# A change to a kernel

A Trainium2 kernel in raw Bass. Each change is traced through the code before it is run; then its result is given, and at the end why.

## The inputs

From the reference program:

~~~python
D_MODEL = 1024
BATCH = 1
SEQ = 1024
DEPTH = 1
GRID_W = 64
MEM_TOKENS = 256
MLSTM_HEADS = 4
MLSTM_QK_DIM = 64
MLSTM_V_DIM = 128
MLSTM_CHUNK = 64
MLSTM_CONV = 5
NA_HEADS = 8
NA_HEAD_DIM = 32
NA_WIN_ROWS = 8
NA_WIN_COLS = 16
MEM_HEADS = 4
MEM_HEAD_DIM = 64
N_BRANCH = 3
D_FF = 4 * D_MODEL
EPS = 1e-6
MLSTM_QK_W = MLSTM_HEADS * MLSTM_QK_DIM
MLSTM_V_W = MLSTM_HEADS * MLSTM_V_DIM
NA_W = NA_HEADS * NA_HEAD_DIM
MEM_W = MEM_HEADS * MEM_HEAD_DIM
IN_SPLITS = (2 * MLSTM_QK_W, MLSTM_V_W, MLSTM_V_W, 2 * MLSTM_HEADS, 2 * MLSTM_HEADS,
             3 * NA_W, MEM_W, N_BRANCH * D_MODEL)
D_IN = sum(IN_SPLITS)
A_DK = 128
A_DV = 128
A_HEADS = D_MODEL // (2 * A_DV)
CONV_K = 4
B_DK = 128
B_DV = 128
B_HEADS = D_MODEL // (2 * B_DV)
ROPE_BASE = 10000.0
CHUNK = 64
N_GROUPS = 8
EXPERTS_PER_GROUP = 8
N_EXPERTS = N_GROUPS * EXPERTS_PER_GROUP
TOP_K = 2
D_EXPERT = 256
A_QK = A_HEADS * A_DK
A_V = A_HEADS * A_DV
A_CONV = 2 * A_QK + A_V
B_QK = B_HEADS * B_DK
def setup_inputs(seed=0):
    out = dict(first_inputs(seed))
    for name, value in second_inputs(seed + 1).items():
        if name != "x":
            out[name + "_2"] = value
    return out
def setup_inputs(seed=0):
    import zlib
    import numpy as np
    out = dict(_drawn_inputs(seed))
    spreads = {}
    factors = {'conv_b': 4.02,
     'b_igate': 8.0,
     'g_na_q': 4.163,
     'g_na_k': 4.412,
     'rpb': 4.382,
     'g_mem': 4.277,
     'g_mem_q': 4.787,
     'g_mem_k': 6.107,
     'attn_norm_2': 3.197,
     'norm_a_2': 6.521,
     'norm_b_2': 8.0,
     'ffn_norm_2': 4.17,
     'final_norm_2': 2.868}
    for name, (base, spread) in spreads.items():
        noise = np.random.default_rng([zlib.crc32(name.encode()), seed]).standard_normal(out[name].shape)
        drawn = base * np.exp(spread * noise) if base else spread * noise
        out[name] = jnp.asarray(drawn.astype(out[name].dtype))
    for name, factor in factors.items():
        out[name] = (out[name] * factor).astype(out[name].dtype)
    return out
~~~

## The kernel

This version passes the check below. Parts that the changes do not touch are left out, as marked.

~~~python
from contextlib import ExitStack
import numpy as np
import concourse.bass as bass
from concourse import mybir
ALU = mybir.AluOpType
ACT = mybir.ActivationFunctionType
AX = mybir.AxisListType
F32 = mybir.dt.float32
I32 = mybir.dt.int32
U32 = mybir.dt.uint32
F32R = mybir.dt.float32r
P = 128
BANK = 512
D = 1024
S = 1024
KT = D // P
TT = S // P
MEM = 256
EPS = 1e-6
D_FF = 4096
M_HEADS, M_QK, M_V, M_CONV = 4, 64, 128, 5
NA_HEADS, NA_HD, GRID_W, WIN_R, WIN_C = 8, 32, 64, 8, 16
MEM_HEADS, MEM_HD = 4, 64
# ... lines 24 to 30 left out
        self.sem = ctx.enter_context(nc.semaphore(name))
# ... lines 32 to 41 left out
class Chip:
    def __init__(self, nc, ctx, io):
        self.nc, self.io, self.ctx = nc, io, ctx
        self.psum = ctx.enter_context(nc.psum_tensor("banks", [P, 8, BANK], F32))
        self.raw = ctx.enter_context(nc.sbuf_tensor("raw_weights", [P, KT, HALF], F32))
# ... lines 47 to 56 left out
    def bank(self, i, n=BANK, parts=P):
        return self.psum[0:parts, i, 0:n]
    def sb(self, mem, name, shape, dt=F32):
        return mem.enter_context(self.nc.sbuf_tensor(name, shape, dt))
    def sem(self, mem, name):
        return mem.enter_context(self.nc.semaphore(name))
# ... lines 63 to 102 left out
C_QK, C_V, C_O, C_NAQK, C_NAV, C_MEMKV = range(6)
# ... lines 104 to 132 left out
        def _(sp):
            load(sp, sizes[0::2])
        @block.scalar
        def _(act):
            load(act, sizes[1::2])
            act.wait_ge(c.consts_landed, 16 * c.n_consts)
# ... lines 139 to 154 left out
        normed = c.sem(mem, name + "_normed")
        transposed = c.sem(mem, name + "_transposed")
        copied = c.sem(mem, name + "_copied")
# ... lines 158 to 169 left out
        block = mem.enter_context(nc.Block())
# ... lines 171 to 187 left out
        def _(act):
            for i in range(n):
                x_there(act, i)
                if i >= 2:
                    act.wait_ge(squared, i - 1)
                nc.scalar.activation(junk[:, i % 2, :], tile(i), ACT.Square, accum_out=ss[:, i:i + 1]).then_inc(squared, 1)
        @block.gpsimd
        def _(pl):
            pool.then_wait(pl, nc.gpsimd.memset(half[:, :], -0.5))
            for i in range(n):
                pl.wait_ge(squared, i + 1)
                pool.then_wait(pl, nc.gpsimd.tensor_scalar(ms[:, i:i + 1], ss[:, i:i + 1], 1.0 / D, EPS, ALU.mult, ALU.add))
                nc.gpsimd.tensor_tensor(rstd[:, i:i + 1], ms[:, i:i + 1], half[:, :], ALU.pow).then_inc(rstd_ready, 1)
# ... lines 201 to 253 left out
        last = pe.matmul(out, acts[:, k, m * P:(m + 1) * P], w[:, k, :], start=(k == 0), stop=(k == kt - 1))
    return last
def mm_channels(pe, out, acts, t0, nt, w, c0, kt=KT):
    for k in range(kt):
        last = pe.matmul(out, w[:, k, c0:c0 + P], acts[:, k, t0:t0 + nt], start=(k == 0), stop=(k == kt - 1))
    return last
PASSES = ((0, 0), (0, 1), (1, 0))
def split_tokens(pe, bank, acts, pair, w, kt=KT):
# ... lines 262 to 268 left out
def split_channels(pe, out, acts, t0, nt, w, c0, kt=KT):
# ... lines 270 to 274 left out
def mlstm_inputs(c, hT, qk_raw, qkT, v_sb, og, row):
    nc = c.nc
    PAD = M_CONV // 2
# ... lines 278 to 281 left out
        copied = c.sem(mem, "in1_copied")
# ... lines 283 to 291 left out
        block = mem.enter_context(nc.Block())
        I, X, T1, DCUM, A, M = range(6)
        @block.sync
        def _(sp):
            c.load_chunks(sp, C_O + 1 + RING)
# ... lines 297 to 387 left out
def mlstm(c, qk_raw, qkT, v_sb, og, m_row, Pt, row, q_wide):
    nc = c.nc
    PAD = M_CONV // 2
    with ExitStack() as mem:
# ... lines 392 to 403 left out
        q_widened = c.sem(mem, "ml_q_widened")
# ... lines 405 to 407 left out
        exp_done = c.sem(mem, "ml_exp_done")
# ... lines 409 to 411 left out
        out_there = c.sem(mem, "ml_out_there")
        out_taken = c.sem(mem, "ml_out_taken")
# ... lines 414 to 418 left out
        I, X, T1, DCUM, A, M = range(6)
# ... lines 420 to 428 left out
        block = mem.enter_context(nc.Block())
# ... lines 430 to 533 left out
        def _(act):
            act.wait_ge(cols_copied, 1)
            def squares(h):
                for t in range(TT):
# ... lines 538 to 540 left out
                    s_act.done(nc.scalar.activation(junk[:, :], hs[:, t // 2, t % 2, h * M_V:(h + 1) * M_V], ACT.Square,
                                                    accum_out=ss[:, i:i + 1]))
# ... lines 543 to 559 left out
        def _(pl):
            s_pool.done(nc.gpsimd.memset(q_wide, 0.0))
            s_pool.then_wait(pl, nc.gpsimd.memset(half[:, :], -0.5))
            def widen(h):
                hp = M_QK * (h % 2)
# ... lines 565 to 569 left out
            for h in range(M_HEADS):
                for j in range(TT):
# ... lines 572 to 576 left out
                    at = w_at(1, j, j)
# ... lines 578 to 580 left out
                    at = w_at(0, j, j)
# ... lines 582 to 586 left out
def attention_inputs(c, hT, memT, naT, v_na, qmT, kmT, v_mem):
    nc = c.nc
    units = [(C_NAQK, hT, m, 512, NA_HD, naT, 0) for m in range(TT)]
# ... lines 590 to 593 left out
    with ExitStack() as mem:
# ... lines 595 to 605 left out
        normed = c.sem(mem, "at_normed")
        turned = c.sem(mem, "at_turned")
        turned_copied = c.sem(mem, "at_turned_copied")
        block = mem.enter_context(nc.Block())
        @block.sync
        def _(sp):
            c.load_chunks(sp, C_BRANCH + 1)
        @block.tensor
        def _(pe):
            def turn(i):
                w = units[i][3]
                pe.wait_ge(normed, i + 1)
                if i >= 2:
                    pe.wait_ge(turned_copied, i - 1)
# ... lines 620 to 622 left out
                last.then_inc(turned, 1)
# ... lines 624 to 634 left out
        def _(act):
            for i, (j, _, m, w, *_) in enumerate(units):
# ... lines 637 to 639 left out
                if i >= NR:
                    act.wait_ge(turned, i - NR + 1)
# ... lines 642 to 650 left out
        def _(pl):
            pool.then_wait(pl, nc.gpsimd.memset(half[:, :], -0.5))
            for i, (_, _, _, w, hd, *_) in enumerate(units):
                g = w // hd
                pl.wait_ge(summed, i + 1)
                pool.then_wait(pl, nc.gpsimd.tensor_scalar(ms[:, i, 0:g], ss[:, i, 0:g], 1.0 / hd, EPS, ALU.mult, ALU.add))
                nc.gpsimd.tensor_tensor(rstd[:, i, 0:g], ms[:, i, 0:g], half[:, :].to_broadcast([P, g]), ALU.pow).then_inc(rstd_ready, 1)
        @block.vector
        def _(dve):
            def copy(i):
                _, _, m, w, _, dst, gain = units[i]
                dve.wait_ge(turned, i + 1)
                nb = w // P
                nc.vector.tensor_tensor(dst[:, 0:nb, m * P:(m + 1) * P],
                                        c.bank(NB + i % 2)[:, 0:w].rearrange("p (a b) -> p a b", a=nb),
                                        c.k["g_heads"][:, gain:gain + nb].unsqueeze(2).to_broadcast([P, nb, P]),
                                        ALU.mult).then_inc(turned_copied, 1)
            for i, (j, _, m, w, hd, *_) in enumerate(units):
                g = w // hd
                dve.wait_ge(taken, i + 1)
                nc.vector.tensor_reduce(ss[:, i, 0:g], sq[:, i % NR, 0:w].rearrange("p (g d) -> p g d", d=hd),
                                        AX.X, ALU.add).then_inc(summed, 1)
                if i >= 2:
                    copy(i - 2)
                dve.wait_ge(rstd_ready, i + 1)
                for lo, hi, q in ((0, 256, j != C_MEMKV), (256, 512, False)):
                    if lo < w:
                        v = raw[:, i % NR, lo:hi].rearrange("p (g d) -> p g d", d=hd)
                        r = rstd[:, i, lo // hd:hi // hd].unsqueeze(2).to_broadcast([P, 256 // hd, hd])
                        ins = nc.vector.scalar_tensor_tensor(v, v, hd ** -0.5 if q else 1.0, r, ALU.mult, ALU.mult)
# ... lines 681 to 918 stand in the diff
    NB = 4
    with ExitStack() as mem:
        turned = c.sem(mem, name + "_turned")
        copied = c.sem(mem, name + "_copied")
        upper_taken = c.sem(mem, name + "_upper_taken")
        block = mem.enter_context(nc.Block())
        @block.tensor
        def _(pe):
            for i, (src, dst, m, w) in enumerate(units):
                if i >= NB:
                    pe.wait_ge(copied, i - NB + 1)
                for k in range(w // P):
                    last = nc.tensor.transpose(c.bank(i % NB)[:, k * P:(k + 1) * P], src[:, m, k * P:(k + 1) * P], c.k["ident"][:, :])
                last.then_inc(turned, 1)
        @block.vector
        def _(dve):
            for i, (src, dst, m, w) in enumerate(units):
                dve.wait_ge(turned, i + 1)
                to = dst[:, 0:w // P, m * P:(m + 1) * P]
                b = c.bank(i % NB)[:, 0:w].rearrange("p (a b) -> p a b", b=P)
                if upper is None:
                    nc.vector.tensor_copy(to, b).then_inc(copied, 1)
                else:
# ... lines 942 to 944 left out
                    take_lower(nc.vector, to, b, up).then_inc(copied, 1)
def gated_branches(c, whole, hT, branches, yT):
# ... lines 947 to 949 left out
    with ExitStack() as mem:
# ... lines 951 to 961 left out
        block = mem.enter_context(nc.Block())
# ... lines 963 to 989 left out
        def _(act):
            for i in range(len(parts)):
                act.wait_ge(gate_there, i + 1)
                if i % 4 == 3:
                    act.sem_inc(c.used, 1)
                if i >= 3:
                    act.wait_ge(multiplied, i - 2)
                nc.scalar.activation(gate[:, i % 3, :], c.bank(i % NB), ACT.Sigmoid).then_inc(gate_done, 1)
        @block.vector
        def _(dve):
# ... lines 1000 to 1004 left out
            for i, (n, b, ch, th) in enumerate(parts):
# ... lines 1006 to 1008 left out
                dst = y if b == 0 else prod[:, i % 2, :]
                if n_added >= 2:
                    dve.wait_ge(added, n_added - 1)
                nc.vector.tensor_tensor(dst, gate[:, i % 3, :], c.bank(NB + i % NB), ALU.mult).then_inc(multiplied, 1)
# ... lines 1013 to 1028 left out
        block = mem.enter_context(nc.Block())
        @block.sync
        def _(sp):
            if first_load is not None:
                sp.dma_start(x_sb[:, :, :], first_load.rearrange("(t p) n -> p t n", p=P)).then_inc(x_there, 16)
            c.load_chunks(sp, load_to)
# ... lines 1035 to 1072 left out
        block = mem.enter_context(nc.Block())
        QUARTERS = D_FF // D
        @block.sync
        def _(sp):
            c.load_chunks(sp, C_IN2 + 2)
# ... lines 1078 to 1138 left out
        block = mem.enter_context(nc.Block())
        @block.sync
        def _(sp):
            sp.dma_start(dram.rearrange("(t p) n -> p t n", p=P), sb_ap).then_inc(stored, 16)
            sp.wait_ge(stored, 16)
def delta_inputs(c, hT, qkv, gate, small, ss, conv):
    nc = c.nc
    PAD = A_CONV_K - 1
# ... lines 1147 to 1150 left out
        zeroed = c.sem(mem, "di_zeroed")
# ... lines 1152 to 1155 left out
        copied = c.sem(mem, "di_copied")
# ... lines 1157 to 1159 left out
        turned = c.sem(mem, "di_turned")
        turned_copied = c.sem(mem, "di_turned_copied")
        squared = c.sem(mem, "di_squared")
        junk = c.sb(mem, "di_junk", [P, G_DIM])
        block = mem.enter_context(nc.Block())
        NB = 4
        @block.sync
        def _(sp):
            c.load_chunks(sp, C_IN2 + 9)
# ... lines 1169 to 1211 left out
                last = nc.tensor.transpose(c.bank(g % NB)[:, m * 8:(m + 1) * 8], small_T[:, m * P:(m + 1) * P], c.k["ident"][0:8, 0:8])
# ... lines 1213 to 1261 left out
            def copy(ch):
                for g in range(2):
                    b = 2 * ch + g
                    dve.wait_ge(turned, b + 1)
                    nc.vector.tensor_copy(qkv[:, 4 * g:4 * g + 4, ch * P:(ch + 1) * P],
                                          c.bank(NB + b % 4).rearrange("p (a b) -> p a b", a=4)).then_inc(turned_copied, 1)
# ... lines 1268 to 1302 left out
GROUPS = 2
GW = 2 * G_DIM
def delta_rule(c, qkv, o, small, ss, scratch):
    nc = c.nc
    H, C = A_HEADS, TT
    with ExitStack() as mem:
# ... lines 1309 to 1312 left out
        qd, decT, attnT, AT, M, X, T, U = (scratch[:, i, :] for i in range(8))
# ... lines 1314 to 1327 left out
        A = Steps(nc, mem, "dr_act_steps")
# ... lines 1329 to 1334 left out
        block = mem.enter_context(nc.Block())
# ... lines 1336 to 1361 left out
                        last = nc.tensor.transpose(head(c.bank(i), h), head(src, h), c.k["ident"][:, :])
# ... lines 1363 to 1377 left out
                        last = nc.tensor.transpose(head(c.bank(2 + gr), h), head(cols(U, gr), h), c.k["ident"][:, :])
# ... lines 1379 to 1556 left out
def retention_inputs(c, hT, q, k, v, gate, tables):
# ... lines 1558 to 1560 left out
    GROUPS = TT // 2
# ... lines 1562 to 1566 left out
        turned = c.sem(mem, "ri_rotated")
        V = Steps(nc, mem, "ri_dve_steps")
        block = mem.enter_context(nc.Block())
        def place(t, i):
            n, m = i // GROUPS % 2, i % GROUPS
            return t[:, 2 * m:2 * m + 2, n * HALF:(n + 1) * HALF]
        def bank(i):
            return c.bank(i % NB).rearrange("p (t n) -> p t n", t=2)
        @block.sync
        def _(sp):
            sp.dma_start(cos[:, :, :], c.io["t_cos"]).then_inc(tables_there, 16)
            sp.dma_start(sin[:, :, :], c.io["t_sin"]).then_inc(tables_there, 16)
            c.load_chunks(sp, C_OUT2 + 1)
        @block.tensor
        def _(pe):
            for i in range(8 * GROUPS):
                j = C_IN2 + 8 + i // GROUPS
                if i % GROUPS == 0:
                    c.wait_split(pe, j)
                if i >= NB:
                    pe.wait_ge(taken, i - NB + 1)
                split_tokens(nc.tensor, c.bank(i % NB), hT, i % GROUPS, c.parts(j)).then_inc(product, 1)
# ... lines 1589 to 1633 left out
        def _(act):
            act.wait_ge(taken, 6 * GROUPS)
            for i in range(6 * GROUPS, 8 * GROUPS):
                act.wait_ge(product, i + 1)
                chunk_used(act, i)
                nc.scalar.activation(place(gate, i), bank(i), ACT.Silu).then_inc(taken, 1)
# ... lines 1640 to 1657 left out
        block = mem.enter_context(nc.Block())
        @block.sync
        def _(sp):
            sp.dma_start(decay[:, :, :], c.io["t_decay"]).then_inc(s["decay"], 16)
# ... lines 1662 to 1684 left out
                        last = nc.tensor.transpose(head(c.bank(i), h), head(src[:, m, :], h), c.k["ident"][:, :])
# ... lines 1686 to 1724 left out
            def finish(m):
                dve.wait_ge(s["ors"], m + 1)
                for h in range(H):
                    ins = nc.vector.scalar_tensor_tensor(head(o[:, m, :], h), head(c.bank(4 + m % 2), h), ors[:, m, h:h + 1],
                                                         head(o[:, m, :], h), ALU.mult, ALU.mult)
                ins.then_inc(s["o_done"], 1)
# ... lines 1731 to 1760 left out
        io = self.c.io
        pick = slice(expert, expert + 1) if isinstance(expert, int) else bass.ds(expert, 1)
        for dst, w in ((self.gate, "w_gate_2"), (self.up, "w_up_2")):
# ... lines 1764 to 1767 left out
        src = self.c.io["w_down_2"][pick, :, :].rearrange("e (k p) n -> p (e k) n", p=P)
# ... lines 1769 to 1772 left out
def route(c, hT, experts, weights, of_token, to_pick, overflow):
    nc = c.nc
    with ExitStack() as mem:
        def t(name, *shape, dt=F32):
            return c.sb(mem, "ro_" + name, [P, *shape], dt)
        E, NG, PG = N_EXPERTS, N_GROUPS, PER_GROUP
# ... lines 1779 to 1786 left out
        M = t("M", TT, E)
# ... lines 1788 to 1790 left out
        rank, place, place2, slotf = (t(n, TT, 2) for n in ("rank", "place", "place2", "slotf"))
# ... lines 1792 to 1812 left out
        block = mem.enter_context(nc.Block())
        @block.sync
        def _(sp):
            sp.wait_ge(logits_there, 2)
            experts.load(sp, 0, 0)
# ... lines 1818 to 1839 left out
            nc.tensor.matmul(c.bank(6)[0:1, 0:P], ovexp[:, :], c.k["ident"][:, :], start=True, stop=True).then_inc(ovrow_there, 1)
# ... lines 1841 to 1948 left out
        at = c.sb(mem, "ex_at", [P, 2], U32)
# ... lines 1950 to 1959 left out
        turned = c.sem(mem, "ex_x_turned")
# ... lines 1961 to 1972 left out
        block = mem.enter_context(nc.Block())
# ... lines 1974 to 2053 left out
            def turn(p, q, n):
                if later(p):
                    pe.wait_ge(xT_ready, p * 2)
                pe.wait_ge(x_there[q], n * 16 + 16)
                pe.sem_inc(passed_pe, 1)
                for k in range(KT):
                    last = nc.tensor.transpose(c.bank(k // 4)[:, k % 4 * P:(k % 4 + 1) * P], xg[:, q, k * P:(k + 1) * P], c.k["ident"][:, :])
                last.then_inc(turned, 1)
# ... lines 2062 to 2070 left out
                    last = nc.tensor.transpose(c.bank(3)[:, f * P:(f + 1) * P], h[:, f * P:(f + 1) * P], c.k["ident"][:, :])
# ... lines 2072 to 2151 left out
def combine(c, x_sb, y_rows, weights, out):
    nc = c.nc
    with ExitStack() as mem:
# ... lines 2155 to 2164 left out
        normed = c.sem(mem, "co_normed")
        stored = c.sem(mem, "co_stored")
        block = mem.enter_context(nc.Block())
        @block.gpsimd
        def _(pl):
            G.then_wait(pl, nc.gpsimd.memset(half[:, :], -0.5))
            for m in range(TT):
                pl.wait_ge(squared, m + 1)
                G.then_wait(pl, nc.gpsimd.tensor_scalar(rstd[:, m:m + 1], ss[:, m:m + 1], 1.0 / D, EPS, ALU.mult, ALU.add))
                nc.gpsimd.tensor_tensor(rstd[:, m:m + 1], rstd[:, m:m + 1], half[:, :], ALU.pow).then_inc(rstd_ready, 1)
        @block.vector
        def _(dve):
            def norm(m):
                dve.wait_ge(rstd_ready, m + 1)
                x = x_sb[:, m, :]
                nc.vector.scalar_tensor_tensor(x, x, rstd[:, m:m + 1], c.k["final_norm"][:, :], ALU.mult, ALU.mult).then_inc(normed, 1)
# ... lines 2181 to 2191 left out
        def _(act):
            for m in range(TT):
                act.wait_ge(summed, 2 * m + 2)
                if m >= 2:
                    act.wait_ge(squared, m - 1)
                nc.scalar.activation(junk[:, m % 2, :], x_sb[:, m, :], ACT.Square, accum_out=ss[:, m:m + 1]).then_inc(squared, 1)
        @block.sync
        def _(sp):
            for m in range(TT):
                sp.dma_start(g[:, m, :, :], y_rows[2 * m * P:2 * (m + 1) * P, :].rearrange("(p k) n -> p k n", k=2)).then_inc(rows_there[m], 16)
            for m in range(TT):
                sp.wait_ge(normed, m + 1)
                sp.dma_start(out[0, m * P:(m + 1) * P, :], x_sb[:, m, :]).then_inc(stored, 16)
            sp.wait_ge(stored, 16 * TT)
# ... lines 2206 to 2210 left out
        def _(pl):
            start = 0
            for i in range(1, len(ids) + 1):
                if i == len(ids) or ids[i] != ids[i - 1] + 1:
                    pl.sem_clear(range(ids[start], ids[i - 1] + 1))
                    start = i
def build(nc, io, out):
    with ExitStack() as ctx:
# ... lines 2219 to 2222 left out
        flat = x_sb[:, :, :].rearrange("p t n -> p (t n)")
# ... lines 2224 to 2228 left out
        hnT = flat[:, 4 * S:6 * S].rearrange("p (k n) -> p k n", k=2)
        hcT = flat[:, 6 * S:8 * S].rearrange("p (k n) -> p k n", k=2)
        with ExitStack() as b1:
            hT = c.sb(b1, "hT", [P, KT, S])
            with ExitStack() as rg:
                c.ring = c.sb(rg, "weight_ring", [P, RING, KT, BANK])
                with ExitStack() as ml:
# ... lines 2236 to 2239 left out
                    tiles += [(mem_rows[i * P:(i + 1) * P, :], c.k["g_mem"], memT, i * P) for i in range(MEM // P)]
                    norm_transpose(c, "n1", tiles, RING, source="dram")
                    qk_raw = c.sb(ml, "qk_raw", [P, 4, S + M_CONV - 1])
                    v_sb = c.sb(ml, "v_m", [P, TT, M_HEADS, M_V + 1])
                    og = c.sb(ml, "og", [P, TT, BANK])
                    m_row = c.sb(ml, "ml_m_row", [8, S])
                    Pt = c.sb(ml, "ml_weights", [P, TT * (TT + 1) * P])
                    def row(i):
                        return m_row[:, :] if i == 5 else Pt[0:8, i * S:(i + 1) * S]
                    mlstm_inputs(c, hT, qk_raw, hmT, v_sb, og, row)
                    mlstm(c, qk_raw, hmT, v_sb, og, m_row, Pt, row, hcT)
                with ExitStack() as at:
                    load_consts(c, at, [("g_heads", [P, 8])])
                    naT = c.sb(at, "naT", [P, 4, S])
                    v_na = c.sb(at, "v_na", [P, TT, 256])
# ... lines 2255 to 2267 stand in the diff
        parts = ctx.enter_context(ExitStack())
        h_parts = part_places(parts, "2")
        with ExitStack() as n2:
            load_consts(c, n2, [("g_ffn_row", [P, D])])
            tiles = [(x_sb[:, i, :], c.k["g_ffn_row"][:, :], h_parts[1], i * P) for i in range(TT)]
            norm_transpose(c, "n2", tiles, 0, upper=h_parts[0], then_split=C_FFN)
        with ExitStack() as ff:
            u_parts = [c.sb(ff, "uT_" + part, [P, KT, S])[:, :, :] for part in ("upper", "lower")]
            ffn(c, h_parts, x_sb, u_parts)
        recycle_semaphores(c)
        second = ctx.enter_context(ExitStack())
        load_consts(c, second, [
# ... lines 2280 to 2296 left out
        with ExitStack() as rt:
            q, k, v = (c.sb(rt, "rt_" + n, [P, TT, BANK]) for n in "qkv")
            with ExitStack() as tb:
                tables = c.sb(tb, "t_cos", [P, TT, P]), c.sb(tb, "t_sin", [P, TT, P])
# ... lines 2301 to 2367 left out
    return np.ascontiguousarray(np.asarray(g).reshape(tiles, P).T)
def rows(g):
    g = np.asarray(g).reshape(1, -1)
    return np.ascontiguousarray(np.repeat(g, P, axis=0))
def head_gains(a):
    names = ("g_na_q", "g_na_k", "g_mem_q", "g_mem_k")
# ... lines 2374 to 2398 stand in the diff
    from concourse.bass_utils import run_bass_kernel_spmd
    a = {k: np.asarray(v) for k, v in inputs.items()}
    arrays = host_constants()
    for name in ("x", "mem"):
        arrays[name] = a[name]
    for name in ("w_in", "w_proj_mlstm", "w_proj_na", "w_mem_kv", "w_proj_mem", "w_out", "w_up", "w_down",
# ... lines 2405 to 2434 left out
    feeds, io = {}, {}
    for name, v in arrays.items():
        v = np.ascontiguousarray(v)
        feeds["in_" + name] = v
        io[name] = nc.dram_tensor("in_" + name, v.shape, mybir.dt.from_np(v.dtype), kind="ExternalInput").ap()
# ... lines 2440 to 2443 left out
~~~

## The check

Each version is built for the chip and then run in the instruction-level simulator with its race detector on. The run must end, and the outputs must be finite and agree with the reference within bounds. A version can fail by a data race, a semaphore race, a deadlock, NaN or inf, wrong values, a read of memory that it has not written, or a refusal by the build. The simulator fills memory that was never written with NaN and refuses most reads of bytes that still belong to an earlier tile.

## Change 1, to the kernel above

~~~diff
--- before.py
+++ after.py
@@ -681,238 +681,204 @@
                 ins.then_inc(normed, 1)
             copy(n - 2)
             copy(n - 1)
-def window_tiles(t):
-    rows_n = S // GRID_W
-    lo = min(max(2 * t - WIN_R // 2, 0), rows_n - WIN_R)
-    hi = min(max(2 * t + 1 - WIN_R // 2, 0), rows_n - WIN_R) + WIN_R
-    return lo // 2, (hi + 1) // 2
-NA_WIDE = 5 * P
-NA_EDGE = [0, 1, TT - 2, TT - 1]
-NA_TABLE = NA_WIDE + len(NA_EDGE) * 4 * P
+def window_row(r):
+    return min(max(r - WIN_R // 2, 0), S // GRID_W - WIN_R)
+WINDOW = WIN_R * GRID_W
+NA_EDGE = (2 * WIN_R - 1) * GRID_W
+NA_TABLE = NA_EDGE + WINDOW
 def bias_at(t):
-    return NA_WIDE + NA_EDGE.index(t) * 4 * P if t in NA_EDGE else 0
-def neighbourhood(c, naT, v_na, h_tok, q_wide):
+    first, second = (window_row(r) - r + WIN_R - 1 for r in (2 * t, 2 * t + 1))
+    return NA_EDGE if first == second else first * GRID_W
+def attention(c, naT, v_na, qmT, kmT, v_mem, hnT, hcT, tables):
     nc = c.nc
-    units = [(h, t) for h in range(NA_HEADS) for t in range(TT)]
+    units = [("mem", t, hp) for t in range(TT) for hp in range(2)]
+    units += [("na", t, 2 * g + x) for g in range(2) for t in range(TT) for x in range(2)]
     n = len(units)
-    NS = 4
+    NS, NP, NT, MK = 3, 6, 3, MEM // P
+    banks_before = [0]
+    rounds_before = [0]
+    for kind, _, hp in units:
+        banks_before.append(banks_before[-1] + (1 if kind == "mem" else 2))
+        rounds_before.append(rounds_before[-1] + (1 if kind == "mem" or hp % 2 else 0))
+    round_of_bank = [rounds_before[u] for u in range(n) for _ in range(banks_before[u + 1] - banks_before[u])]
     with ExitStack() as mem:
-        bias = c.sb(mem, "na_bias", [P, 2, NA_TABLE])
-        sc = c.sb(mem, "na_scores", [P, NS, NA_WIDE])
-        pT = c.sb(mem, "na_pT", [P, 2, NA_WIDE])
-        mx = c.sb(mem, "na_max", [P, n])
-        nmx = c.sb(mem, "na_negmax", [P, n])
-        den = c.sb(mem, "na_den", [P, n])
-        rden = c.sb(mem, "na_rden", [P, n])
-        bias_there = [c.sem(mem, f"na_bias_there_{i}") for i in range(2)]
-        zeroed = c.sem(mem, "na_zeroed")
-        q_widened = c.sem(mem, "na_q_widened")
-        scores = c.sem(mem, "na_scores_there")
-        biased = c.sem(mem, "na_biased")
-        max_ready = c.sem(mem, "na_max_ready")
-        exp_done = c.sem(mem, "na_exp_done")
-        turned = c.sem(mem, "na_turned")
-        turned_copied = c.sem(mem, "na_turned_copied")
-        out_there = c.sem(mem, "na_out_there")
-        rden_ready = c.sem(mem, "na_rden_ready")
-        out_taken = c.sem(mem, "na_out_taken")
+        v_odd = c.sb(mem, "at_v_odd", [P, TT - 1, 256])
+        sc = c.sb(mem, "at_scores", [P, NS, 2, WINDOW])
+        pT = c.sb(mem, "at_pT", [P, NP, BANK])
+        mx = c.sb(mem, "at_max", [P, n, 2])
+        nmx = c.sb(mem, "at_negmax", [P, n, 2])
+        den = c.sb(mem, "at_den", [P, n, 2])
+        rden = c.sb(mem, "at_rden", [P, n, 2])
+        odd_there = c.sem(mem, "at_v_odd_there")
+        bias_there = [c.sem(mem, f"at_bias_there_{i}") for i in range(len(tables))]
+        scores = c.sem(mem, "at_scores_there")
+        biased = c.sem(mem, "at_biased")
+        max_ready = c.sem(mem, "at_max_ready")
+        exp_done = c.sem(mem, "at_exp_done")
+        rden_ready = c.sem(mem, "at_rden_ready")
+        normed = c.sem(mem, "at_normed")
+        turned = c.sem(mem, "at_p_turned")
+        copied = c.sem(mem, "at_p_copied")
+        out_there = c.sem(mem, "at_out_there")
+        out_taken = c.sem(mem, "at_out_taken")
         block = mem.enter_context(nc.Block())
-        def pair(i):
-            return c.psum[:, 2 * i:2 * i + 2, :].rearrange("p b n -> p (b n)")
-        @block.gpsimd
-        def _(pl):
-            nc.gpsimd.memset(q_wide, 0.0).then_inc(zeroed, 1)
-            pl.wait_ge(zeroed, 1)
-            for h in range(NA_HEADS):
-                hp = NA_HD * (h % 4)
-                if h >= 4:
-                    pl.wait_ge(scores, TT * (h - 3))
-                nc.gpsimd.tensor_copy(q_wide[hp:hp + NA_HD, h % 4, :], naT[hp:hp + NA_HD, h // 4, :]).then_inc(q_widened, 1)
-                pl.wait_ge(q_widened, h + 1)
+        def place(head):
+            return head % len(tables)
+        def na_before(u):
+            return sum(kind == "na" for kind, _, _ in units[:u])
+        def region(r):
+            return slice(r % 4 * P, (r % 4 + 1) * P)
         @block.sync
         def _(sp):
-            for h in range(NA_HEADS):
-                if h >= 2:
-                    sp.wait_ge(biased, TT * (h - 1))
-                sp.dma_start(bias[:, h % 2, :], c.io["na_bias"][h]).then_inc(bias_there[h % 2], 16)
+            sp.dma_start(v_odd[0:64, :, :], v_na[64:P, 0:TT - 1, :]).then_inc(odd_there, 16)
+            sp.dma_start(v_odd[64:P, :, :], v_na[0:64, 1:TT, :]).then_inc(odd_there, 16)
+            for head in range(NA_HEADS):
+                if head >= len(tables):
+                    earlier = head - len(tables)
+                    last = units.index(("na", TT - 1, earlier // 2))
+                    sp.wait_ge(biased, 2 * na_before(last) + earlier % 2 + 1)
+                sp.dma_start(tables[place(head)], c.io["na_bias"][head]).then_inc(bias_there[place(head)], 16)
         @block.tensor
         def _(pe):
-            def score(i):
-                h, t = units[i]
-                k0, k1 = window_tiles(t)
-                if t == 0:
-                    pe.wait_ge(q_widened, h + 1)
+            def score(u):
+                kind, t, hp = units[u]
+                if u >= 2:
+                    pe.wait_ge(max_ready if units[u - 2][0] == "na" else exp_done, u - 1)
+                b = 2 * (u % 2)
+                for j in range(2):
+                    if kind == "mem":
+                        rows = slice(MEM_HD * j, MEM_HD * (j + 1))
+                        last = nc.tensor.matmul(c.bank(b + j, MEM), qmT[rows, hp, t * P:(t + 1) * P], kmT[rows, hp, :], start=True, stop=True)
+                        continue
+                    lo = NA_HD * ((2 * hp + j) % 4)
+                    rows = slice(lo, lo + NA_HD)
+                    for e in range(2):
+                        at = t * P + e * GRID_W
+                        k0 = window_row(2 * t + e) * GRID_W
+                        last = nc.tensor.matmul(c.psum[e * GRID_W:(e + 1) * GRID_W, b + j, :], naT[rows, hp // 2, at:at + GRID_W],
+                                                naT[rows, 2 + hp // 2, k0:k0 + WINDOW], start=True, stop=True,
+                                                tile_position=(lo, e * GRID_W))
+                last.then_inc(scores, 1)
+            def turn(u):
+                pe.wait_ge(normed, u + 1)
+                for i in range(banks_before[u], banks_before[u + 1]):
+                    if i >= NT:
+                        pe.wait_ge(copied, i - NT + 1)
+                    for k in range(4):
+                        if units[u][0] == "mem":
+                            p = sc[:, u % NS, k // MK, k % MK * P:(k % MK + 1) * P]
+                        else:
+                            p = sc[:, u % NS, i - banks_before[u], k * P:(k + 1) * P]
+                        last = nc.tensor.transpose(c.bank(4 + i % NT)[:, k * P:(k + 1) * P], p, c.k["ident"][:, :])
+                    last.then_inc(turned, 1)
+            def values(u):
+                kind, t, hp = units[u]
+                if rounds_before[u + 1] == rounds_before[u]:
+                    return
+                r = rounds_before[u]
+                pe.wait_ge(copied, banks_before[u + 1])
+                if r >= 4:
+                    pe.wait_ge(out_taken, r - 3)
+                if kind == "mem":
+                    for k in range(MK):
+                        for j in range(2):
+                            at = (MK * j + k) * P
+                            head = 2 * hp + j
+                            last = nc.tensor.matmul(c.psum[MEM_HD * j:MEM_HD * (j + 1), 7, region(r)],
+                                                    v_mem[:, k, head * MEM_HD:(head + 1) * MEM_HD],
+                                                    pT[:, banks_before[u] % NP, at:at + P], start=(k == 0), stop=(k == MK - 1))
+                else:
+                    if r == 2 * TT:
+                        pe.wait_ge(odd_there, 32)
+                    for e in range(2):
+                        row = window_row(2 * t + e)
+                        v = v_odd if row % 2 else v_na
+                        for k in range(4):
+                            for j in range(4):
+                                head = hp // 2 * 4 + j
+                                i = banks_before[u - 1] + j
+                                at = r % 4 * P + e * GRID_W
+                                last = nc.tensor.matmul(c.psum[NA_HD * j:NA_HD * (j + 1), 7, at:at + GRID_W],
+                                                        v[:, row // 2 + k, head * NA_HD:(head + 1) * NA_HD],
+                                                        pT[:, i % NP, k * P + e * GRID_W:k * P + (e + 1) * GRID_W],
+                                                        start=(k == 0), stop=(k == 3), tile_position=(0, NA_HD * j))
+                last.then_inc(out_there, 1)
+            score(0)
+            for i in range(n + 2):
+                if i + 1 < n:
+                    score(i + 1)
+                if 1 <= i <= n:
+                    turn(i - 1)
                 if i >= 2:
-                    pe.wait_ge(biased, i - 1)
-                keys = (k1 - k0) * P
-                for lo in range(0, keys, BANK):
-                    hi = min(lo + BANK, keys)
-                    last = nc.tensor.matmul(pair(i % 2)[:, lo:hi], q_wide[:, h % 4, t * P:(t + 1) * P],
-                                            naT[:, 2 + h // 4, k0 * P + lo:k0 * P + hi], start=True, stop=True)
-                last.then_inc(scores, 1)
-            def turn(i):
-                h, t = units[i]
-                k0, k1 = window_tiles(t)
-                pe.wait_ge(exp_done, i + 1)
-                if i >= 2:
-                    pe.wait_ge(out_taken, i - 1)
-                for k in range(k1 - k0):
-                    last = nc.tensor.transpose(pair(2 + i % 2)[:, k * P:(k + 1) * P], sc[:, i % NS, k * P:(k + 1) * P], c.k["ident"][:, :])
-                last.then_inc(turned, 1)
-            def values(i):
-                h, t = units[i]
-                k0, k1 = window_tiles(t)
-                pe.wait_ge(turned_copied, i + 1)
-                for k in range(k1 - k0):
-                    last = nc.tensor.matmul(pair(2 + i % 2)[:, 768:768 + NA_HD], pT[:, i % 2, k * P:(k + 1) * P],
-                                            v_na[:, k0 + k, h * NA_HD:(h + 1) * NA_HD], start=(k == 0), stop=(k == k1 - k0 - 1))
-                last.then_inc(out_there, 1)
+                    values(i - 2)
+        @block.vector
+        def _(dve):
+            def maximum(u):
+                kind, t, hp = units[u]
+                dve.wait_ge(scores, u + 1)
+                b = 2 * (u % 2)
+                if kind == "mem":
+                    nc.vector.tensor_reduce(nmx[:, u, :], c.psum[:, b:b + 2, 0:MEM], AX.X, ALU.max, negate=True).then_inc(max_ready, 1)
+                    return
+                if u >= NS:
+                    dve.wait_ge(turned, banks_before[u - NS + 1])
+                at = bias_at(t)
+                for j in range(2):
+                    head = 2 * hp + j
+                    if t == 0:
+                        dve.wait_ge(bias_there[place(head)], 16 * (head // len(tables) + 1))
+                    nc.vector.tensor_tensor_reduce(sc[:, u % NS, j, :], c.bank(b + j), tables[place(head)][:, at:at + WINDOW],
+                                                   1.0, -3.0e38, ALU.add, ALU.max, mx[:, u, j:j + 1]).then_inc(biased, 1)
+                dve.wait_ge(biased, 2 * na_before(u + 1))
+                nc.vector.tensor_scalar(nmx[:, u, :], mx[:, u, :], -1.0, None, ALU.mult).then_inc(max_ready, 1)
+            def normalise(u):
+                w = MEM if units[u][0] == "mem" else WINDOW
+                dve.wait_ge(exp_done, u + 1)
+                nc.vector.reciprocal(rden[:, u, :], den[:, u, :]).then_inc(rden_ready, 1)
+                dve.wait_ge(rden_ready, u + 1)
+                for j in range(2):
+                    p = sc[:, u % NS, j, 0:w]
+                    ins = nc.vector.tensor_scalar(p, p, rden[:, u, j:j + 1], None, ALU.mult)
+                ins.then_inc(normed, 1)
+            def take(u):
+                kind, t, hp = units[u]
+                if rounds_before[u + 1] == rounds_before[u]:
+                    return
+                r = rounds_before[u]
+                dve.wait_ge(out_there, r + 1)
+                dst = hcT[:, hp, t * P:(t + 1) * P] if kind == "mem" else hnT[:, hp // 2, t * P:(t + 1) * P]
+                nc.vector.tensor_copy(dst, c.bank(7)[:, region(r)]).then_inc(out_taken, 1)
             for i in range(n + 3):
                 if i < n:
-                    score(i)
-                if 2 <= i < n + 2:
-                    turn(i - 2)
+                    maximum(i)
+                if 1 <= i <= n:
+                    normalise(i - 1)
                 if i >= 3:
-                    values(i - 3)
-        @block.vector
-        def _(dve):
-            def finish(i):
-                h, t = units[i]
-                dve.wait_ge(exp_done, i + 1)
-                nc.vector.reciprocal(rden[:, i:i + 1], den[:, i:i + 1]).then_inc(rden_ready, 1)
-                dve.wait_ge(rden_ready, i + 1)
-                dve.wait_ge(out_there, i + 1)
-                nc.vector.tensor_scalar(h_tok[:, t, h * NA_HD:(h + 1) * NA_HD], pair(2 + i % 2)[:, 768:768 + NA_HD],
-                                        rden[:, i:i + 1], None, ALU.mult).then_inc(out_taken, 1)
-            for i, (h, t) in enumerate(units):
-                k0, k1 = window_tiles(t)
-                w, at = (k1 - k0) * P, bias_at(t)
-                if t == 0:
-                    dve.wait_ge(bias_there[h % 2], 16 * (h // 2 + 1))
-                dve.wait_ge(scores, i + 1)
-                if i >= NS:
-                    dve.wait_ge(turned, i - NS + 1)
-                nc.vector.tensor_tensor_reduce(sc[:, i % NS, 0:w], pair(i % 2)[:, 0:w], bias[:, h % 2, at:at + w],
-                                               1.0, -3.0e38, ALU.add, ALU.max, mx[:, i:i + 1]).then_inc(biased, 1)
-                dve.wait_ge(biased, i + 1)
-                nc.vector.tensor_scalar(nmx[:, i:i + 1], mx[:, i:i + 1], -1.0, None, ALU.mult).then_inc(max_ready, 1)
-                if i >= 3:
-                    finish(i - 3)
-            for i in range(n - 3, n):
-                finish(i)
+                    take(i - 3)
         @block.scalar
         def _(act):
-            def copy(i):
-                k0, k1 = window_tiles(units[i][1])
-                w = (k1 - k0) * P
-                act.wait_ge(turned, i + 1)
-                if i >= 2:
-                    act.wait_ge(out_there, i - 1)
-                nc.scalar.activation(pT[:, i % 2, 0:w], pair(2 + i % 2)[:, 0:w], ACT.Copy).then_inc(turned_copied, 1)
-            for i, (h, t) in enumerate(units):
-                k0, k1 = window_tiles(t)
-                w = (k1 - k0) * P
-                act.wait_ge(max_ready, i + 1)
-                nc.scalar.activation(sc[:, i % NS, 0:w], sc[:, i % NS, 0:w], ACT.Exp, bias=nmx[:, i:i + 1],
-                                     accum_out=den[:, i:i + 1]).then_inc(exp_done, 1)
-                if i >= 2:
-                    copy(i - 2)
-            copy(n - 2)
-            copy(n - 1)
-def memory_attention(c, qmT, kmT, v_mem, h_tok, q_wide):
-    nc = c.nc
-    MK = MEM // P
-    with ExitStack() as mem:
-        pr = c.sb(mem, "me_p", [P, 2, MEM_HEADS, MEM])
-        pT = c.sb(mem, "me_pT", [P, 2, MEM_HEADS * MEM])
-        nmx = c.sb(mem, "me_negmax", [P, TT, MEM_HEADS])
-        den = c.sb(mem, "me_den", [P, TT, MEM_HEADS])
-        rden = c.sb(mem, "me_rden", [P, TT, MEM_HEADS])
-        scores = c.sem(mem, "me_scores_there")
-        zeroed = c.sem(mem, "me_zeroed")
-        q_widened = c.sem(mem, "me_q_widened")
-        max_ready = c.sem(mem, "me_max_ready")
-        exp_done = c.sem(mem, "me_exp_done")
-        turned = c.sem(mem, "me_turned")
-        turned_copied = c.sem(mem, "me_turned_copied")
-        out_there = c.sem(mem, "me_out_there")
-        rden_ready = c.sem(mem, "me_rden_ready")
-        out_taken = c.sem(mem, "me_out_taken")
-        block = mem.enter_context(nc.Block())
-        def pair(i):
-            return c.psum[:, 2 * i:2 * i + 2, :].rearrange("p b n -> p (b n)")
-        @block.tensor
-        def _(pe):
-            for i in range(TT + 1):
-                if i < TT:
-                    if i >= 2:
-                        pe.wait_ge(exp_done, MEM_HEADS * (i - 1))
-                    else:
-                        pe.wait_ge(q_widened, MEM_HEADS)
-                        pe.wait_ge(zeroed, MEM_HEADS)
-                    for h in range(MEM_HEADS):
-                        last = nc.tensor.matmul(pair(i % 2)[:, h * MEM:(h + 1) * MEM], q_wide[:, h, i * P:(i + 1) * P],
-                                                kmT[:, h // 2, :], start=True, stop=True)
-                    last.then_inc(scores, 1)
+            def exps(u):
+                kind = units[u][0]
+                act.wait_ge(max_ready, u + 1)
+                if kind == "mem" and u >= NS:
+                    act.wait_ge(turned, banks_before[u - NS + 1])
+                for j in range(2):
+                    w = MEM if kind == "mem" else WINDOW
+                    p = sc[:, u % NS, j, 0:w]
+                    src = c.bank(2 * (u % 2) + j, MEM) if kind == "mem" else p
+                    ins = nc.scalar.activation(p, src, ACT.Exp, bias=nmx[:, u, j:j + 1], accum_out=den[:, u, j:j + 1])
+                ins.then_inc(exp_done, 1)
+            def copies(u):
+                for i in range(banks_before[u], banks_before[u + 1]):
+                    act.wait_ge(turned, i + 1)
+                    if i >= NP:
+                        act.wait_ge(out_there, round_of_bank[i - NP] + 1)
+                    nc.scalar.activation(pT[:, i % NP, :], c.bank(4 + i % NT), ACT.Copy).then_inc(copied, 1)
+            for i in range(n + 1):
+                if i < n:
+                    exps(i)
                 if i:
-                    u = i - 1
-                    pe.wait_ge(exp_done, MEM_HEADS * i)
-                    if u:
-                        pe.wait_ge(turned_copied, u)
-                    for h in range(MEM_HEADS):
-                        for k in range(MK):
-                            at = (h * MK + k) * P
-                            last = nc.tensor.transpose(pair(2)[:, at:at + P], pr[:, u % 2, h, k * P:(k + 1) * P], c.k["ident"][:, :])
-                    last.then_inc(turned, 1)
-                    pe.wait_ge(turned_copied, u + 1)
-                    if u >= 2:
-                        pe.wait_ge(out_taken, u - 1)
-                    for h in range(MEM_HEADS):
-                        for k in range(MK):
-                            at = (h * MK + k) * P
-                            last = nc.tensor.matmul(c.bank(6 + u % 2)[:, h * MEM_HD:(h + 1) * MEM_HD], pT[:, u % 2, at:at + P],
-                                                    v_mem[:, k, h * MEM_HD:(h + 1) * MEM_HD], start=(k == 0), stop=(k == MK - 1))
-                    last.then_inc(out_there, 1)
-        @block.vector
-        def _(dve):
-            for h in range(MEM_HEADS):
-                other = MEM_HD * (1 - h % 2)
-                nc.vector.memset(q_wide[other:other + MEM_HD, h, :], 0.0).then_inc(zeroed, 1)
-            for i in range(TT + 1):
-                if i < TT:
-                    dve.wait_ge(scores, i + 1)
-                    nc.vector.tensor_reduce(nmx[:, i, :], pair(i % 2).rearrange("p (h k) -> p h k", k=MEM), AX.X, ALU.max,
-                                            negate=True).then_inc(max_ready, 1)
-                if i:
-                    u = i - 1
-                    dve.wait_ge(exp_done, MEM_HEADS * i)
-                    nc.vector.reciprocal(rden[:, u, :], den[:, u, :]).then_inc(rden_ready, 1)
-                    dve.wait_ge(rden_ready, i)
-                    dve.wait_ge(out_there, i)
-                    nc.vector.tensor_tensor(h_tok[:, u, :].rearrange("p (h d) -> p h d", d=MEM_HD),
-                                            c.bank(6 + u % 2)[:, 0:256].rearrange("p (h d) -> p h d", d=MEM_HD),
-                                            rden[:, u, :].unsqueeze(2).to_broadcast([P, MEM_HEADS, MEM_HD]),
-                                            ALU.mult).then_inc(out_taken, 1)
-        @block.scalar
-        def _(act):
-            for h in range(MEM_HEADS):
-                hp = MEM_HD * (h % 2)
-                nc.scalar.activation(q_wide[hp:hp + MEM_HD, h, :], qmT[hp:hp + MEM_HD, h // 2, :], ACT.Copy).then_inc(q_widened, 1)
-            for i in range(TT + 1):
-                if i < TT:
-                    act.wait_ge(max_ready, i + 1)
-                    if i >= 2:
-                        act.wait_ge(turned, i - 1)
-                    for h in range(MEM_HEADS):
-                        nc.scalar.activation(pr[:, i % 2, h, :], pair(i % 2)[:, h * MEM:(h + 1) * MEM], ACT.Exp,
-                                             bias=nmx[:, i, h:h + 1],
-                                             accum_out=den[:, i, h:h + 1]).then_inc(exp_done, 1)
-                if i:
-                    u = i - 1
-                    act.wait_ge(turned, i)
-                    if u >= 2:
-                        act.wait_ge(out_there, u - 1)
-                    nc.scalar.activation(pT[:, u % 2, :], pair(2), ACT.Copy).then_inc(turned_copied, 1)
+                    copies(i - 1)
 def transpose_tokens(c, name, pairs, upper=None):
     nc = c.nc
     units = [(src, dst, m, w) for src, dst, w in pairs for m in range(TT)]
@@ -2255,13 +2221,11 @@
                     qmT = c.sb(at, "qmT", [P, 2, S])
                     kmT = c.sb(at, "kmT", [P, 2, MEM])
                     v_mem = c.sb(at, "v_mem", [P, MEM // P, 256])
-                    na_tok = c.sb(at, "na_tok", [P, TT, 256])
-                    me_tok = c.sb(at, "me_tok", [P, TT, 256])
                     attention_inputs(c, hT, memT, naT, v_na, qmT, kmT, v_mem)
-                    q_wide = flat[:, 4 * S:8 * S].rearrange("p (k n) -> p k n", k=4)
-                    neighbourhood(c, naT, v_na, na_tok, q_wide)
-                    memory_attention(c, qmT, kmT, v_mem, me_tok, q_wide)
-                    transpose_tokens(c, "tr1", [(na_tok, hnT, 256), (me_tok, hcT, 256)])
+                    ring = c.ring[:, :, :, :].rearrange("p r k n -> p (r k n)")
+                    tables = [ring[:, i * NA_TABLE:(i + 1) * NA_TABLE] for i in range(5)]
+                    tables.append(c.sb(at, "na_bias", [P, NA_TABLE])[:, :])
+                    attention(c, naT, v_na, qmT, kmT, v_mem, hnT, hcT, tables)
             h_parts = part_places(b1, "1")
             gated_branches(c, hT, h_parts, [(hmT, io["w_proj_mlstm"]), (hnT, io["w_proj_na"]), (hcT, io["w_proj_mem"])], hT)
             project_add(c, "out1", h_parts, C_OUT, x_sb, C_FFN + 1, first_load=x_rows, whole=hT)
@@ -2374,25 +2338,17 @@
     cols = [np.tile(a[n][0], P // a[n].shape[1]) for n in names for _ in range(2)]
     return np.ascontiguousarray(np.stack(cols, axis=1))
 def window_bias(rpb):
-    rows_n = S // GRID_W
     flat = rpb.reshape(NA_HEADS, -1)
     outside = flat.shape[1]
     flat = np.concatenate([flat, np.full((NA_HEADS, 1), -1.0e30, np.float32)], axis=1)
-    index = np.full((P, NA_TABLE), outside, np.int64)
-    p = np.arange(P)
-    col = p % GRID_W
-    c0 = np.clip(col - WIN_C // 2, 0, GRID_W - WIN_C)
-    for t in [2] + NA_EDGE:
-        k0, k1 = window_tiles(t)
-        row = 2 * t + p // GRID_W
-        r0 = np.clip(row - WIN_R // 2, 0, rows_n - WIN_R)
-        key = k0 * P + np.arange((k1 - k0) * P)
-        krow, kcol = key // GRID_W, key % GRID_W
-        inside = ((krow[None] >= r0[:, None]) & (krow[None] < r0[:, None] + WIN_R)
-                  & (kcol[None] >= c0[:, None]) & (kcol[None] < c0[:, None] + WIN_C))
-        at = (krow[None] - row[:, None] + WIN_R - 1) * (2 * WIN_C - 1) + kcol[None] - col[:, None] + WIN_C - 1
-        b = bias_at(t)
-        index[:, b:b + len(key)] = np.where(inside, at, outside)
+    p = np.arange(P)[:, None]
+    col, odd = p % GRID_W, p // GRID_W
+    first = np.clip(col - WIN_C // 2, 0, GRID_W - WIN_C)
+    at = np.arange(NA_TABLE)[None]
+    key = at % GRID_W
+    off = np.where(at < NA_EDGE, at // GRID_W - odd, (at - NA_EDGE) // GRID_W + WIN_R // 2 - 1)
+    inside = (off >= 0) & (key >= first) & (key < first + WIN_C)
+    index = np.where(inside, off * (2 * WIN_C - 1) + key - col + WIN_C - 1, outside)
     return np.ascontiguousarray(flat[:, index])
 def kernel(**inputs):
     import concourse.bacc as bacc
~~~

### Trace

1. Hunks in order.
- Hunk 1: `window_tiles`, `neighbourhood` and `memory_attention` give way to `window_row` and one `attention`. `WINDOW` = 512, `NA_EDGE` = 960, `NA_TABLE` = 1472. There are 16 "mem" units, then 32 "na" units, n = 48. SBUF: `v_odd`, `sc` [P,3,2,512], `pT` [P,6,512], `mx`, `nmx`, `den`, `rden`. PSUM: scores in banks 0-3, transposes in banks 4-6, values in four regions of bank 7. Semaphores: `odd_there`, six `bias_there`, `scores`, `biased`, `max_ready`, `exp_done`, `rden_ready`, `at_normed`, `turned`, `copied`, `out_there`, `out_taken`.
- Hunk 2: `na_tok`, `me_tok`, `q_wide` and the `tr1` transposes go. Five bias tables alias `c.ring`, a sixth is a new tensor `na_bias`. `hnT` and `hcT` are written directly.
- Hunk 3: `window_bias` builds a [8,128,1472] table by row offset.

2. Counters. `banks_before[u]` = u up to 16, then 16+2(u-16), ending at 80. `rounds_before[u]` = u up to 16; unit 16 (hp 0) adds no round, unit 17 is round 16, unit 47 is round 31. `round_of_bank` gives banks 16-19 round 16.

3. Queue orders. PE trip i: score(i+1), turn(i-1), values(i-2). DVE trip i: maximum(i), normalise(i-1), take(i-3). ACT trip i: exps(i), copies(i-1).

4. Does the schedule lock up in the mem part? PE: score0, score1, then score(2) needs `exp_done` >= 1. exps(0) needs only maximum(0). turn(0) needs normalise(0), which DVE reaches after maximum(1), needing score(1), already issued. values(0) in trip 2 needs `copied` >= 1, from copies(0) after exps(1) and turn(0). values(4) in trip 6 needs take(0), DVE trip 3, which needs values(0). All point backwards.

5. Does it lock up in the na part? turn(17), PE trip 18, covers banks 18, 19 and needs `copied` >= 16, 17: copies(15) and the first copy of unit 16, which needs turn(16) from trip 17 and `out_there` >= 11. turn(19), trip 20, banks 22, 23, needs `copied` >= 20, 21; bank 20's copy needs `out_there` >= 15, values(14), trip 16. turn(20), trip 21, needs the copy of bank 22, which waits `out_there` >= 17, values(17), trip 19. turn(21), trip 22, bank 27 needs the copy of bank 24: round 16 again. turn(22), trip 23, needs the copies of banks 25, 26; bank 26 waits on round 17, values(19), trip 21. maximum(u) waits turn(u-3), PE trip u-2, before score(u+1). No cycle appears; the last trips repeat this pattern.

6. Bias loads. Head 6 waits `biased` >= 2·`na_before`(30)+1 = 29, the first reduce of unit 30 (t = 7, hp 0), the last reader of table 0. Head 7 waits 30. Unit 33 (hp 3, t 0) waits `bias_there[0]` >= 32. One DMA per semaphore is in flight at a time, so the counts are unambiguous. `odd_there` is waited at the full 32.

7. Score banks. score(u) rewrites the pair of unit u-2. For a mem unit the readers are `tensor_reduce` and the two Exp activations; `exp_done` >= u-1 follows both, since exps waits on `max_ready`. For an na unit `max_ready` follows `dve.wait_ge(biased, ...)`. The two heads use different row tiles and land in different banks `b + j`; the two e halves share a row tile and use different column tiles, so the row-tile rule for banks is kept.

8. Banks 4-6 and `pT`. turn waits `copied` >= i-2 before reusing bank 4+i%3. copies waits the round that read slot i-6. values(17) reads slots of banks 16-19 after `copied` >= 20. `sc` slot reuse waits `turned` >= `banks_before[u-2]`, the end of turn(u-3). These close.

9. Bank 7. Question: is take(r), a VectorE read `nc.vector.tensor_copy(dst, c.bank(7)[:, region(r)])`, kept apart from the matmuls of the following round into `c.psum[..., 7, region(r)]`? The only PE guard is `if r >= 4: pe.wait_ge(out_taken, r - 3)`, which protects the same columns four rounds back.
- take(0) is in DVE trip 3, after maximum(3) and normalise(2), waiting `out_there` >= 1.
- values(1) is in PE trip 3, after score(4) and turn(2). turn(2) waits `normed` >= 3, raised by normalise(2), the instruction just ahead of take(0). values(1) waits only `copied` >= 2.
- Nothing makes values(1) wait for take(0), and nothing makes take(0) wait for values(1). The first later link is turn(3) in trip 4, waiting normalise(3), which comes after values(1) was issued.
Both are released by the same increment: the copy reads columns 0-127 on all 128 partitions, and the matmuls write columns 128-255 on all four quadrants of the same bank.

10. Is a disjoint column range enough? The Trainium skill, page "PSUM — Partial Sum Buffer", states that two engines on one bank × quadrant at once raise `PSUM_COLLISION` even on disjoint columns, and that guarding has to be by bank and quadrant, not by address. So take(0) against values(1) is an unordered pair on bank 7, and it recurs on each mem round: take(r) against values(r+1). In the na part take(17), DVE trip 20, precedes normalise(20), which turn(20) awaits in PE trip 21 before values(19), so those rounds, the last aside, are ordered through `normed`. The fault sits in rounds 0-15, and once more in take(45) against values(47), whose PE trip 49 has no `turn`. The removed code alternated banks `6 + u % 2` behind `out_taken` >= u-1, a by-bank guard that went with it.

11. Accumulation flags in bank 7. Mem: j selects partitions 0-63 or 64-127, separate quadrants, so each `start` clears only its own bits. Na: j selects one quadrant each; e = 0 finishes k = 3 before e = 1 starts, and clearing touches bits, not data. The sums hold.

12. Ring alias. Five tables span 7360 floats, ring slot 0 and most of slot 1 (4096 each). `attention_inputs` calls `c.load_chunks(sp, C_BRANCH + 1)`, so a prefetched chunk may lie in some slot. `RING` and the slot mapping are in left-out lines; this stays open.

13. Bias values. t = 0: rows 0, 1 both have window row 0; first = 7, second = 6, `bias_at` = 448. For odd partitions off = at//64-1, starting at 6, matching. t = 3: windows 2 and 3, first = second = 3, the edge table with off = 3+k. t = 2: windows 0 and 1, both 3. t = 6: rows 12, 13, window 8, first 3, second 2, at 192. t = 7: 1 and 0. The largest slice ends at 960. `v_odd[:, m]` starts at token 128m+64; odd row 7 reads m = 3..6, inside TT-1 = 7.

14. Operands and names. Each DVE instruction has at most one PSUM tensor input; GpSimd is no longer used. `at_normed` repeats a name from `attention_inputs`, whose scope has closed; the Trainium skill does not say how repeated names are handled. `hnT` and `hcT` are fully written by take over 32 rounds. The net SBUF total cannot be formed from the printed lines.

15. Weighing. No deadlock or value fault was found. The unordered pair on bank 7 exists on every schedule and is met at round 0 against round 1, early in the block. The ring alias and the repeated name are only possible. The forecast is a PSUM bank conflict reported as a data race.

Verdict before the run: it fails with a data race (chance of passing: 22 in 100).

### Result

The version failed with a data race.

~~~text
PsumBankConflict: PSUM bank conflict (core 0): PE WRITE(banks) and the earlier DVE READ(banks) both use PSUM bank 7, partitions 0-31, and nothing orders them: the earlier instruction is DVE instruction #514 and engine PE is only synchronized with DVE instructions through #513.
Prior Instruction I-4328 : DVE TensorCopy wait:S[at_out_there]>=1 out=[dt.float32@x_set+6144:[[8192, 128], [1, 128]]] in=[dt.float32@banks_set+3584:[[4096, 128], [1, 128]]]  update:S[at_out_taken]++1
Current Instruction I-3048 :  PE Matmult wait:S[at_p_copied]>=2 out=[dt.float32@banks_set+3712:[[4096, 64], [1, 128]]] in=[dt.float32@at_pT_set+512:[[3072, 128], [1, 128]], dt.float32@v_mem_set+128:[[512, 128], [1, 64]]] start_tensor_calc=True stop_tensor_calc=False tile_size=(128, 64) tile_position=(0, 0) 
~~~

## Trying a fix

Step 9 found this, and step 10 gave the rule: DVE #514 is `take(0)`, reading bank 7 at offset 3584; the unordered matmul at 3712 is `values(1)`. Each round needs the previous take finished, so the guard must count r takes; the four column regions cannot replace it.

~~~diff
--- before.py
+++ after.py
@@ -778,6 +778,6 @@
                 r = rounds_before[u]
                 pe.wait_ge(copied, banks_before[u + 1])
-                if r >= 4:
-                    pe.wait_ge(out_taken, r - 3)
+                if r >= 1:
+                    pe.wait_ge(out_taken, r)
                 if kind == "mem":
                     for k in range(MK):
~~~

Every write to bank 7 now follows the copy of the round before, and `out_there` already orders the copy after its own matmuls. The tighter wait could lock up, but `take(u-1)` in DVE trip u+2 needs only `score(u+2)`, `values(u-1)` and earlier PE work, all issued before `values(u)`. The na rounds have one more unit of slack. The ring alias rests on left-out lines and could still hide a fault; that is the main doubt. Chance of passing: 83 in 100.

The patched version passed the check.

The run confirms that bank 7 is now ordered and that no lockup follows; the patched version was not run on a chip. The patch cures the fault: in rounds 1-15 and in round 31 a round's matmuls can no longer overlap the previous copy. "the guard must count r takes" is too strong for rounds 16-30: there the previous copy was already ordered first through `normed`, and the new count adds no order. "needs only `score(u+2)`, `values(u-1)` and earlier PE work" omits ScalarE: normalise(u+1) also awaits exps(u+1).

## Why change 1 failed

The deciding rule comes from the Trainium skill, page "PSUM — Partial Sum Buffer": two engines on one bank and quadrant at once collide even at disjoint columns. On a chip an overlap raises `PSUM_COLLISION` and the copy can read wrong data (not run here). Before the change, `memory_attention` was protected by `c.bank(6 + u % 2)` behind `pe.wait_ge(out_taken, u - 1)`.

The trace in hindsight. The forecast was right, and steps 9 and 10 decided it.

Step 9 overstates: "Both are released by the same increment" is false, since take(0) waits `out_there` >= 1 and values(1) waits `copied` >= 2. Step 10's "it recurs on each mem round" is one too wide: round 16 is values(17), PE trip 19, behind turn(18) and normalise(18), DVE trip 19, which follows take(15) in trip 18. The exposed takes are rounds 0-14 and round 30, 16 pairs; the last pair of the mem part includes values(15), so "The fault sits in rounds 0-15" holds for that part. Step 13's "The largest slice ends at 960" holds only for the slices below `NA_EDGE`; the edge slice runs from 960 to 1472.

Step 12 rested on left-out lines, and step 14 left the repeated `at_normed` open. The patched version keeps the ring alias and that name, so neither fails the check.

To carry over. When a change packs several rotating outputs into column regions of one PSUM bank, check that each TensorE write is ordered against every VectorE or ScalarE access of that bank and quadrant, directly or through other instructions, and not only against those of the same columns.
